# A change to a kernel

A Trainium2 kernel in Tile. Each change is traced through the code before it is run; then its result is given, and at the end why.

## The inputs

From the reference program:

~~~python
D_MODEL = 1024
BATCH = 1
SEQ = 2048
DEPTH = 1
D_MIX = D_MODEL
D_RET = D_MIX // 2
D_POOL = D_MIX - D_RET
RET_HEADS = 8
RET_HEAD_DIM = D_RET // RET_HEADS
RET_CHUNK = 128
ROPE_BASE = 10000.0
POOL_WINDOWS = (2, 4, 8, 16)
POOL_GROUPS = len(POOL_WINDOWS)
POOL_GROUP_DIM = D_POOL // POOL_GROUPS
D_IN_PROJ = 4 * D_RET + D_POOL
N_EXPERTS = 32
TOP_K = 4
D_EXPERT = D_MODEL
SWIGLU_LIMIT = 7.0
SWIGLU_ALPHA = 1.702
PLE_DIM = 256
NORM_EPS = 1e-5
GN_EPS = 1e-5
D_MIX_2 = D_MODEL
ATTN_WIDTH = D_MIX_2 // 2
SSM_WIDTH = D_MIX_2 - ATTN_WIDTH
QK_NOPE_DIM = 128
QK_ROPE_DIM = 64
V_HEAD_DIM = 128
N_ATTN_HEADS = ATTN_WIDTH // V_HEAD_DIM
Q_RANK = D_MODEL // 4
KV_RANK = D_MODEL // 8
ROPE_THETA = 10000.0
Q_BLOCK = 128
SSM_GROUP_CH = 16
SSM_GROUPS = SSM_WIDTH // SSM_GROUP_CH
SSM_STATE = 64
DT_MIN = 1e-3
DT_MAX = 1e-1
EPS = 1e-6
SPLITS = (Q_RANK, KV_RANK, QK_ROPE_DIM, ATTN_WIDTH, SSM_WIDTH, SSM_WIDTH)
D_IN = sum(SPLITS)
_drawn_inputs = setup_inputs
def setup_inputs(seed=0):
    out = dict(first_inputs(seed))
    for name, value in second_inputs(seed + 1).items():
        if name != "x":
            out[name + "_2"] = value
    return out
def setup_inputs(seed=0):
    import zlib
    import numpy as np
    out = dict(_drawn_inputs(seed))
    spreads = {}
    factors = {'expert_b_gate_up': 4.244,
     'expert_b_down': 3.424,
     'norm_ple_w': 37.163,
     's5_lam_re_2': 200.0,
     'b_glu_2': 8.0,
     's5_lam_im_2': 30.176,
     's5_log_dt_2': 31.552,
     's5_b_re_2': 41.736,
     's5_b_im_2': 42.016,
     's5_c_re_2': 41.368,
     's5_c_im_2': 41.968}
    for name, (base, spread) in spreads.items():
        noise = np.random.default_rng([zlib.crc32(name.encode()), seed]).standard_normal(out[name].shape)
        drawn = base * np.exp(spread * noise) if base else spread * noise
        out[name] = __import__('jax').numpy.asarray(drawn.astype(out[name].dtype))
    for name, factor in factors.items():
        out[name] = (out[name] * factor).astype(out[name].dtype)
    return out
~~~

## The kernel

This version passes the check below. Parts that the changes do not touch are left out, as marked.

~~~python
import heapq
import math
from collections import deque
from contextlib import ExitStack
import numpy as np
import concourse.bacc as bacc
import concourse.bass as bass
import concourse.tile as tile
from concourse import mybir
from concourse.bass import ds
from concourse.bass_utils import run_bass_kernel_spmd
from concourse.masks import make_identity
# ... lines 13 to 24 left out
NE = 32
# ... lines 26 to 39 left out
CAPS = [312, 304, 296, 288, 288, 280, 280, 280, 280, 272, 272, 272, 272, 264, 264, 264] + [260] * 3 + [256] * 13
# ... lines 41 to 45 left out
def _const_table():
# ... lines 47 to 73 left out
    col[:32, 2] = CAPS
# ... lines 75 to 78 left out
class G:
    def __init__(self):
        self.tick, self.seq, self.queue = 0, 0, []
    def later(self, n, f):
        self.seq += 1
        heapq.heappush(self.queue, (self.tick + n, self.seq, f))
# ... lines 85 to 88 left out
    def steps(self, n, gen):
        def go():
            for _ in gen:
                self.later(n, go)
                break
        go()
    def drain(self):
        while self.queue:
            self.tick = max(self.tick, self.queue[0][0])
            heapq.heappop(self.queue)[2]()
def cst(S, name, rows=128):
# ... lines 100 to 103 left out
    S.nc.vector.tensor_tensor(lo, src, hi.bitcast(F32), op=OP.subtract)
# ... lines 105 to 109 left out
def piece(S, src, shape, g=None):
    nc = S.nc
    raw = S.wp.tile([128, 1024], F32, name="raw", bufs=S.wbufs[0])
    hi = S.wp.tile([128, 1024], F32R, name="whi", bufs=S.wbufs[1])
# ... lines 114 to 134 left out
def rsqrt(S, pool, v, k, out=None, tag="rs"):
# ... lines 136 to 151 left out
    S.nc.scalar.activation(junk, x, AF.Square, accum_out=out)
def rsqrt1(S, pool, v, out=None, tag="rm"):
# ... lines 154 to 168 left out
def row_rstd(S, pool, x, n, eps, out=None, tag="rm"):
# ... lines 170 to 174 left out
    return rsqrt1(S, pool, ss, out, tag=tag)
# ... lines 176 to 220 left out
def phase_a(S):
    nc, A, X = S.nc, S.A, S.X
    with ExitStack() as es:
        S.right = es.enter_context(ExitStack())
        c = S.right.enter_context(S.tc.tile_pool(name="a_c", bufs=1, side="right", reuse_waits="tile"))
        p = es.enter_context(S.tc.tile_pool(name="a_p", bufs=2, reuse_waits="tile"))
        S.ps = es.enter_context(S.tc.tile_pool(name="a_ps", bufs=2, space=PSUM, reuse_waits="tile"))
# ... lines 228 to 255 left out
        S.tt = (("rope1", 1), ("gn_d", 1), ("gn_sq", 1))
# ... lines 257 to 313 left out
        def block(b):
# ... lines 315 to 324 left out
            def u_done(t, ps):
                us[t] = p.tile([128, 512], F32, name="u", bufs=2)
                nc.scalar.mul(us[t], ps, rsA[:, b * 4 + t:b * 4 + t + 1])
                S.later(1, lambda: u_trans(t))
                if t == 3:
                    S.later(4, pool_start)
            def pool_start():
# ... lines 332 to 334 left out
                def run(g, fin):
                    if fin is not None:
                        fin()
                    if g < 4:
                        nf = pool_group(b, g, uT)
                        S.later(3, lambda: run(g + 1, nf))
# ... lines 341 to 366 left out
            def q_done(t, ps):
                q = p.tile([128, 512], F32, name="qt", bufs=3)
                rope(t, ps, "decq", q)
                S.later(2 + 4 * t, lambda: ret_t(b * 4 + t, q, k4[t], v4[t], g4[t]))
            def ret_t(i, q, k, v, sg):
# ... lines 372 to 377 left out
                S.later(1, lambda: ret_s(i, qT, kT, k, v, sg))
            def ret_s(i, qT, kT, k, v, sg):
# ... lines 380 to 389 left out
                S.later(2, lambda: ret_y(i, qT, k, v, sg, Sm))
            def ret_y(i, qT, k, v, sg, Sm):
# ... lines 392 to 423 left out
                S.later(6, lambda: ret_o(i, sg))
# ... lines 425 to 433 left out
            if b < 3:
                xs = {}
                for t in range(4):
                    i = b * 4 + 4 + t
                    S.later((2, 6, 16, 20)[t], lambda i=i: xs.__setitem__(i, norm(i)))
                    S.later((8, 12, 30, 31)[t], lambda i=i: trans(i, xs[i]))
# ... lines 440 to 444 left out
        S.drain()
def phase_b(S, p, hTs):
# ... lines 447 to 450 left out
    S.ones = c.tile([128, 128], F32, name="ones")
# ... lines 452 to 482 left out
    def post1(i, h):
# ... lines 484 to 499 left out
        S.later(3, lambda: post2(i, xm))
    def post2(i, xm):
# ... lines 502 to 508 left out
        S.later(1, lambda: post3(i, xT))
    def post3(i, xT):
# ... lines 511 to 535 left out
        S.later(1, lambda: post4(i, oh, m, macc, e4, pr))
# ... lines 537 to 539 left out
    def post4(i, oh, m, macc, e4, pr):
        ps = S.ps.tile([128, NE], F32, name="ret", bufs=2)
        nc.tensor.matmul(ps, S.ones, macc, start=True, stop=False)
# ... lines 543 to 548 left out
        for k in range(4):
            sc = nc.gpsimd.indirect_dma_start(
                out=X["list"], out_offset=bass.IndirectOffsetOnAxis(ap=dst[:, k:k + 1], axis=0),
# ... lines 552 to 568 left out
    for b in range(4):
        hh = [[None, None] for _ in range(4)]
        def done(q, b=b, hh=hh):
            def f(t, ps):
# ... lines 573 to 577 left out
                if q == 1:
                    S.later(1 + 2 * t, lambda h=hh[t]: post1(i, h))
            return f
        chunk(b, 0, done(0))
        for t in range(4):
            if b < 3:
                S.later((2, 4, 15, 16)[t], lambda i=b * 4 + 4 + t: load(i))
        if b == 3:
            for i in range(NT):
                S.later(2 + i if i < 8 else 8 + i, lambda i=i: p_turn(i))
# ... lines 588 to 590 left out
        S.xp = S.xs.enter_context(S.tc.tile_pool(name="c_x", bufs=1, side="right", reuse_waits="tile"))
        scr = p.tile([128, 2112], F32, name="sscr", tag="uT", bufs=1)
        S.steps(1, sort_experts(S, scr))
    S.later(14, sort)
    wp = A["ple_proj_w"][0].rearrange("(k p) f -> p k f", p=128)
# ... lines 596 to 607 left out
def empty_list(S, p):
# ... lines 609 to 616 left out
    lv = X["list"].rearrange("(p k c) o -> p k c o", p=128, k=4)
# ... lines 618 to 624 left out
def sort_experts(S, scr):
# ... lines 626 to 655 left out
    S.erow = c.tile([128, NE], I32, name="s_erow")
# ... lines 657 to 659 left out
    S.ecol = c.tile([NE, 1], I32, name="s_ecol")
# ... lines 661 to 672 left out
    S.nover = c.tile([1, 1], I32, name="s_nover")
# ... lines 674 to 690 left out
    S.ov = c.tile([1, 2, NOV], I32, name="s_ov")
    nc.vector.tensor_copy(S.ov[:, 0, :], ps[0:1, 0, :NOV])
    nc.vector.scalar_tensor_tensor(S.ov[:, 1, :], cst(S, "iota96", 1), 128.0, ps[0:1, 1, :NOV],
                                   op0=OP.mult, op1=OP.add)
    S.slots = {}
    start(S, 0)
def blocks(n):
    return [(o, min(128, n - o)) for o in range(0, n, 128)]
class Slot:
    pass
def fetch(S, s, entries):
    nc, X, p = S.nc, S.X, S.xp
    s.ent = p.tile([128, 3, 2], I32, name="ent", bufs=3)
    nb = len(blocks(s.n))
    nc.sync.dma_start(s.ent[:, :nb], entries.rearrange("(c p) o -> p c o", p=128))
    s.half = p.tile([128, 2, 3], I32, name="half", bufs=3)
    s.row = p.tile([128, 3], I32, name="row", bufs=3)
    nc.vector.tensor_scalar(s.row[:, :nb], s.ent[:, :nb, 0], float(T), None, op0=OP.min)
    for h in range(2):
        nc.vector.tensor_scalar(s.half[:, h, :nb], s.ent[:, :nb, 0], 2.0, float(h), op0=OP.mult, op1=OP.add)
    s.rows = []
    for b, (o, m) in enumerate(blocks(s.n)):
        r = p.tile([128, D], F32, name="rows", bufs=4)
        nc.gpsimd.indirect_dma_start(
            out=r[:m], out_offset=None, in_=X["xm"],
            in_offset=bass.IndirectOffsetOnAxis(ap=s.row[:m, b:b + 1], axis=0))
        s.rows.append(r)
def start(S, j):
    s = S.slots[j] = Slot()
    s.n = CAPS[j]
    s.e = S.nc.sync.value_load(S.erow[0:1, j:j + 1], min_val=0, max_val=NE - 1)
    fetch(S, s, S.X["list"][ds(s.e * LE, len(blocks(s.n)) * 128)])
def phase_c(S):
    nc, A, X = S.nc, S.A, S.X
    wg = A["expert_w_gate_up"][0]
    wd = A["expert_w_down"][0]
    with ExitStack() as es:
        p = es.enter_context(S.tc.tile_pool(name="c_p", bufs=2, reuse_waits="tile"))
        S.ps = es.enter_context(S.tc.tile_pool(name="c_ps", bufs=2, space=PSUM, reuse_waits="tile"))
        bgT = p.tile([128, 16, NE], F32, name="bgT", bufs=1)
        bdT = p.tile([128, 8, NE], F32, name="bdT", bufs=1)
        def biases():
            br = p.tile([NE, 2 * D], F32, name="br", bufs=1)
            nc.gpsimd.indirect_dma_start(
                out=br, out_offset=None, in_=A["expert_b_gate_up"][0],
                in_offset=bass.IndirectOffsetOnAxis(ap=S.ecol[:, 0:1], axis=0))
            bv = br.rearrange("e (f s) -> e s f", s=2)
            for s in range(2):
                ps = S.ps.tile([128, 512], F32, name="tp", bufs=2)
                for f in range(8):
                    nc.tensor.transpose(ps[:, f * NE:(f + 1) * NE], bv[:, s, f * 128:(f + 1) * 128],
                                        S.ident[:NE, :NE])
                nc.vector.tensor_scalar(bgT[:, s * 8:s * 8 + 8, :], ps[:, :8 * NE].rearrange("p (f e) -> p f e", e=NE),
                                        float(s), None, op0=OP.add)
            bd = p.tile([NE, D], F32, name="bd", tag="br", bufs=1)
            nc.gpsimd.indirect_dma_start(
                out=bd, out_offset=None, in_=A["expert_b_down"][0],
                in_offset=bass.IndirectOffsetOnAxis(ap=S.ecol[:, 0:1], axis=0))
            ps = S.ps.tile([128, 512], F32, name="tp", bufs=2)
            for f in range(8):
                nc.tensor.transpose(ps[:, f * NE:(f + 1) * NE], bd[:, f * 128:(f + 1) * 128], S.ident[:NE, :NE])
            nc.vector.tensor_copy(bdT, ps[:, :8 * NE].rearrange("p (f e) -> p f e", e=NE))
        def prepare(s, j):
            s.xT = (p.tile([128, 8, s.n], F32R, name="xTh", bufs=2), p.tile([128, 8, s.n], F32R, name="xTl", bufs=2))
            s.bias = (lambda f: bgT[:, f, j:j + 1], lambda f: bgT[:, 8 + f, j:j + 1])
            s.bd = lambda f: bdT[:, f, j:j + 1]
        def turn(s, b, q):
            o, m = blocks(s.n)[b]
            ps = S.ps.tile([128, 4, 128], F32, name="tp", bufs=2)
            for k in range(4):
                nc.tensor.transpose(ps[:, k, :m], s.rows[b][:m, (q * 4 + k) * 128:(q * 4 + k + 1) * 128],
                                    S.ident[:m, :m])
            split(S, s.xT[0][:, q * 4:q * 4 + 4, o:o + m], s.xT[1][:, q * 4:q * 4 + 4, o:o + m], ps[:, :, :m])
        def weights(src, deint):
            raw = S.wp.tile([128, 1024], F32, name="raw", bufs=S.wbufs[0])
            hi = S.wp.tile([128, 1024], F32R, name="whi", bufs=S.wbufs[1])
            lo = S.wp.tile([128, 1024], F32R, name="wlo", bufs=S.wbufs[1])
            nc.sync.dma_start(raw.rearrange("p (k f) -> p k f", k=4), src)
            rv = raw.rearrange("p (k f s) -> p k s f", k=4, s=2) if deint else \
                raw.rearrange("p (k s f) -> p k s f", k=4, s=2)
            h = hi.rearrange("p (k s f) -> p k s f", k=4, s=2)
# ... lines 772 to 784 stand in the diff
                            mm3(S, acc[g][:, :s.n], (h[:, k, g, :], lw[:, k, g, :]),
                                (s.xT[0][:, kk, :], s.xT[1][:, kk, :]), kk == 0, kk == 7)
                    if kh == 1:
                        swiglu(s, f, acc)
                    S.pump()
        def swiglu(s, f, acc):
            n = s.n
            g = p.tile([128, n], F32, name="swg")
            sg = p.tile([128, n], F32, name="sws")
            u = p.tile([128, n], F32, name="swu")
            bg, bu = s.bias
            nc.vector.tensor_scalar(g, acc[0][:, :n], bg(f), 7.0, op0=OP.add, op1=OP.min)
            nc.scalar.activation(sg, g, AF.Sigmoid, scale=1.702)
            nc.vector.tensor_scalar(u, acc[1][:, :n], bu(f), 8.0, op0=OP.add, op1=OP.min)
            nc.vector.scalar_tensor_tensor(u, u, -6.0, g, op0=OP.max, op1=OP.mult)
            nc.vector.tensor_mul(u, u, sg)
            split(S, s.aT[0][:, f, :], s.aT[1][:, f, :], u)
        def down(s, e):
            w = wd[ds(e, 1)].rearrange("o (k p) f -> p (o k) f", p=128)
            yT, adds = {}, []
            def back(h):
                for b, (o, m) in enumerate(blocks(s.n)):
                    ps = S.ps.tile([128, 512], F32, name="tp", bufs=2)
                    for k in range(4):
                        nc.tensor.transpose(ps[:m, k * 128:(k + 1) * 128], yT[h * 4 + k][:, o:o + m], S.ident)
                    y = p.tile([128, 512], F32, name="yrow", bufs=3)
                    nc.scalar.mul(y[:m], ps[:m], s.ent[:m, b, 1:2].bitcast(F32))
                    add = nc.gpsimd.indirect_dma_start(
                        out=X["h1"], out_offset=bass.IndirectOffsetOnAxis(ap=s.half[:m, h, b:b + 1], axis=0),
                        in_=y[:m], in_offset=None, compute_op=OP.add)
                    for a in adds:
                        S.tc.declare_no_dep(add.ins, a.ins, reason="an expert has no token twice")
                    adds.append(add)
            for d in range(4):
                acc = [S.ps.tile([128, 512], F32, name="acc", bufs=4) for _ in range(2)]
                for kh in range(2):
                    h, lw = weights(w[:, kh * 4:kh * 4 + 4, d * 256:(d + 1) * 256], False)
                    for g in range(2):
                        for k in range(4):
                            kk = kh * 4 + k
                            mm3(S, acc[g][:, :s.n], (h[:, k, g, :], lw[:, k, g, :]),
                                (s.aT[0][:, kk, :], s.aT[1][:, kk, :]), kk == 0, kk == 7)
                    if kh == 1:
                        for g in range(2):
                            t = p.tile([128, s.n], F32, name="yT", bufs=8)
                            nc.scalar.activation(t, acc[g][:, :s.n], AF.Identity, bias=s.bd(d * 2 + g))
                            yT[d * 2 + g] = t
                        if d % 2 == 1:
                            S.later(2, lambda d=d: back(d // 2))
                    S.pump()
# ... lines 835 to 856 stand in the diff
            s.n = 128
            e = nc.sync.value_load(S.ov[0:1, 0, ds(i, 1)], min_val=0, max_val=NE - 1)
            r = nc.sync.value_load(S.ov[0:1, 1, ds(i, 1)], min_val=0, max_val=(NE - 1) * LE + T)
            b2 = p.tile([128, 8, 2], F32, name="b2", bufs=1)
            nc.sync.dma_start(b2, A["expert_b_gate_up"][0][ds(e, 1)].rearrange("o (f p s) -> p (o f) s", p=128, s=2),
                              allow_slow_non_contiguous=True)
            b1 = p.tile([128, 8], F32, name="b1", bufs=1)
            nc.sync.dma_start(b1, A["expert_b_down"][0][ds(e, 1)].rearrange("o (f p) -> p (o f)", p=128),
                              allow_slow_non_contiguous=True)
            nc.vector.tensor_scalar(b2[:, :, 1], b2[:, :, 1], 1.0, None, op0=OP.add)
            s.bias = (lambda f: b2[:, f, 0:1], lambda f: b2[:, f, 1:2])
            s.bd = lambda f: b1[:, f:f + 1]
            fetch(S, s, X["list"][ds(r, 128)])
            s.xT = (p.tile([128, 8, s.n], F32R, name="xTh", bufs=2), p.tile([128, 8, s.n], F32R, name="xTl", bufs=2))
            for q in range(2):
                turn(s, 0, q)
# ... lines 873 to 878 stand in the diff
    for kp in range(nk // 2):
        wh, wl = piece(S, src(kp), (2, cols), None if g is None else g[:, kp * 2:kp * 2 + 2])
        for t in range(4):
            for k in range(2):
                kk = kp * 2 + k
                mm3(S, acc[t], (hT[t][0][:, kk, :], hT[t][1][:, kk, :]), (wh[:, k, :], wl[:, k, :]),
                    kk == 0, kk == nk - 1)
            if kp == nk // 2 - 1:
                done(t, acc[t])
            S.pump()
def phase_dz(S):
    nc, A, X = S.nc, S.A, S.X
    with ExitStack() as es:
        p = es.enter_context(S.tc.tile_pool(name="d_p", bufs=2, reuse_waits="tile"))
        S.ps = es.enter_context(S.tc.tile_pool(name="d_ps", bufs=2, space=PSUM, reuse_waits="tile"))
        h2 = X["h1"][0:2 * T].rearrange("(p i q) d -> p i (q d)", i=NT, q=2)
        wpg = A["ple_gate_w"][0].rearrange("(k p) f -> p k f", p=128)
        w_in = A["w_in_2"][0].rearrange("(k p) f -> p k f", p=128)
        w_uq = A["w_uq_2"][0].rearrange("(k p) (h d) -> p k h d", p=128, d=192)
        w_ukv = A["w_ukv_2"][0]
        hT, hh = {}, {}
        order(p, (("stg", 512, 4), ("go", D, 1), ("hTl", D, 8), ("hTh", D, 8, 4), ("zTh", 1536, 1), ("zTl", 1536, 1), ("zn", 512, 3),
                  ("kr", 64, 2), ("krh", 64, 2), ("rope2", 256, 1), ("kst", 512, 1), ("qr", 256, 2), ("qrs", 256, 2),
                  ("uqr_h", 512, 1), ("uqr_l", 512, 1), ("gz", 384, 1), ("cos", 512, 1), ("sin", 512, 1),
                  ("sins", D, 1), ("sq_j", 512, 1), ("g_fin", D, 1), ("hg", D, 1), ("sig", 512, 2), ("ppl", 512, 2),
                  ("h", D, 8)))
        rsD = p.tile([128, NT], F32, name="rsD", bufs=1)
        ssD = p.tile([128, NT], F32, name="ssD", bufs=1)
        ss1 = p.tile([128, NT], F32, name="ss1", bufs=1)
        ss2 = p.tile([128, NT], F32, name="ss2", bufs=1)
        rsZ = p.tile([128, NT], F32, name="rsZ", bufs=1)
        def accs(n):
            return [S.ps.tile([128, 512], F32, name="acc", bufs=4)[:, :n] for _ in range(4)]
        def turn(i, x):
            hi = p.tile([128, 8, 128], F32R, name="hTh", bufs=8)
            lo = p.tile([128, 8, 128], F32R, name="hTl", bufs=8)
            for q in range(2):
                ps = S.ps.tile([128, 4, 128], F32, name="tp", bufs=2)
                transposes(S, ps, x[:, q * 512:(q + 1) * 512], 4)
                split(S, hi[:, q * 4:q * 4 + 4, :], lo[:, q * 4:q * 4 + 4, :], ps)
            return hi, lo
        def d_prep(i):
            hh[i] = p.tile([128, D], F32, name="h", bufs=8)
            nc.gpsimd.dma_start(hh[i], h2[:, i, :])
            squares(S, p, hh[i], D, ssD[:, i:i + 1])
            if i % 4 == 3:
                g = slice(i - 3, i + 1)
                nc.vector.tensor_scalar(ssD[:, g], ssD[:, g], 1.0 / D, 1e-5, op0=OP.mult, op1=OP.add)
                rsqrt(S, p, ssD[:, g], 4, rsD[:, g])
        def d_turn(i):
            hT[i] = turn(i, hh[i])
        for t in range(4):
            d_prep(t)
        g_ple = columns(S, p, A["norm_ple_w"], "g_ple")
        for t in range(4):
            d_turn(t)
        gzc = columns(S, p, A["final_norm_w"].rearrange("(o f) -> o f", o=1), "gzc")
        g_pre = columns(S, p, A["pre_norm_g_2"], "g_pre")
        nc.vector.tensor_mul(gzc, gzc, g_pre)
        g_fin = p.tile([128, D], F32, name="g_fin", bufs=1)
        nc.sync.dma_start(g_fin, bcast_row(A["final_norm_w"], D))
        pos = load_positions(S, p, A["positions_2"], True)
        cos = p.tile([128, 16, 32], F32, name="cos", bufs=1)
        sin = p.tile([128, 16, 32], F32, name="sin", bufs=1)
        S.tt = (("sig", 2), ("ppl", 2), ("stg", 4))
        trig(S, p, pos, cos, sin)
        sins = p.tile([128, 16, 2, 32], F32, name="sins", bufs=1)
        nc.vector.tensor_scalar(sins[:, :, 0, :], sin, -1.0, None, op0=OP.mult)
        nc.vector.tensor_copy(sins[:, :, 1, :], sin)
        gz = p.tile([128, 384], F32, name="gz", bufs=1)
        nc.sync.dma_start(gz[:, 0:256], bcast_row(A["q_norm_g_2"], 256))
        nc.sync.dma_start(gz[:, 256:384], bcast_row(A["kv_norm_g_2"], 128))
        go = p.tile([128, D], F32, name="go", bufs=1)
        nc.sync.dma_start(go[:, 0:512], bcast_row(A["attn_out_g_2"], 512))
        nc.sync.dma_start(go[:, 512:1024], bcast_row(A["ssm_out_g_2"], 512))
        def d_done(b, q):
            def f(t, ps):
                i = b * 4 + t
                sg = p.tile([128, 512], F32, name="sig", bufs=2)
                pp = p.tile([128, 512], F32, name="ppl", bufs=2)
# ... lines 959 to 963 left out
                if q == 1:
                    S.later((2 if b == 0 else 20) + 4 * t, lambda: z_prep(i))
# ... lines 966 to 983 left out
        def z_turn(i):
            hT["z", i] = turn(i, hh[i])
# ... lines 986 to 1003 left out
        def c0_done(b):
            zT[b] = (p.tile([128, 3, 512], F32R, name="zTh", bufs=1), p.tile([128, 3, 512], F32R, name="zTl", bufs=1))
            def f(t, ps):
                zn = p.tile([128, 512], F32, name="zn", bufs=3)
                nc.scalar.activation(zn[:, 0:448], ps, AF.Copy, scale=rsZ[:, b * 4 + t:b * 4 + t + 1])
                S.later(1, lambda: c0_norm(b, t, zn))
            return f
        def c0_norm(b, t, zn):
# ... lines 1012 to 1026 left out
            S.later(4, lambda: z_t(b, t, zn))
# ... lines 1028 to 1048 left out
            wh = S.wp.tile([128, 1024], F32R, name="whi", bufs=S.wbufs[1])
# ... lines 1050 to 1105 left out
        def d_group(b):
            if b == 0:
                for t in range(4):
                    S.later((1, 6, 11, 16)[t], lambda i=4 + t: d_prep(i))
                    S.later((8, 14, 20, 26)[t], lambda i=4 + t: d_turn(i))
            else:
                for t in range(4):
                    S.later((4, 8, 12, 30)[t], lambda i=b * 4 - 4 + t: z_turn(i))
# ... lines 1114 to 1116 left out
        def z_group(b):
# ... lines 1118 to 1120 left out
            if b < 2:
                for t in range(4):
                    i = b * 4 + 8 + t
                    S.later((40, 44, 48, 52)[t], lambda i=i: d_prep(i))
                    S.later((46, 50, 54, 60)[t], lambda i=i: d_turn(i))
            elif b == 2:
                for t in range(4):
                    S.later((8, 16, 24, 32)[t], lambda i=12 + t: z_turn(i))
            ch(0, 448, c0_done(b))
            S.later(10, lambda b=b: S.steps(1, heads(b)))
# ... lines 1131 to 1142 left out
        S.drain()
# ... lines 1144 to 1164 left out
        raw = p.tile([32, 2, 64], F32, name="v5_raw", bufs=1)
# ... lines 1166 to 1284 left out
            raw = p.tile([128, 2, 64], F32, name="v5_craw", bufs=1)
# ... lines 1286 to 1346 left out
            dg = p.tile([16, 4, 16], F32, name="v5_dg", bufs=1)
# ... lines 1348 to 1352 left out
def s5_main(S, p):
# ... lines 1354 to 1380 left out
    for e8 in range(4):
        XS = [p.tile([128, 8, 128], F32, name="m5_X%d" % c, bufs=1) for c in range(2)]
        UG = []
        for c4 in (2 * e8, 2 * e8 + 1):
# ... lines 1385 to 1395 left out
            for g2 in range(2):
                ps = S.ps.tile([128, 4, 128], F32, name="s5", bufs=S.s5bufs)
# ... lines 1398 to 1403 left out
            for c in range(2):
                ps = S.ps.tile([128, 4, 128], F32, name="s5", bufs=S.s5bufs)
# ... lines 1406 to 1452 left out
        for c4 in (2 * e8, 2 * e8 + 1):
# ... lines 1454 to 1469 left out
            for g2 in range(2):
                ps = S.ps.tile([128, 2, 256], F32, name="s5", bufs=S.s5bufs)
# ... lines 1472 to 1483 left out
def phase_att(S):
    nc, A, X = S.nc, S.A, S.X
    scale = 192.0 ** -0.5
    with ExitStack() as es:
        p = es.enter_context(S.tc.tile_pool(name="e_p", bufs=2, reuse_waits="tile"))
        S.ps = es.enter_context(S.tc.tile_pool(name="e_ps", bufs=2, space=PSUM, reuse_waits="tile"))
        S.s5bufs = 1
        order(p, (("mx", 4, 2), ("nm", 1, 2), ("dn", 4, 2), ("rd", 1, 6), ("ph", 512, 3), ("pl", 512, 3), ("P", 512, 12),
                  ("ot", 256, 1), ("a2", 256, 2), ("vh", 512, 6), ("vl", 512, 6), ("ld", 512, 2), ("qh", 512, 2),
                  ("ql", 512, 2), ("krT", T, 1), ("kh", 512, 6), ("kl", 512, 6)))
        krT = p.tile([128, T], F32R, name="krT", bufs=1)
        early = dict(name="ld", tag="P", bufs=12)
        def load(src, hname, lname, bufs, kw=dict(name="ld", bufs=2)):
# ... lines 1497 to 1503 left out
        def load_k(h, c, *kw):
            return load(X["kT"][h, :, c * 512:(c + 1) * 512], "kh", "kl", 6, *kw)
# ... lines 1506 to 1517 left out
        K, V, Q = {}, {}, {}
        Q[0, 0] = load_q(0, 0)
        for c in range(4):
            ld = p.tile([128, 512], F32, **early)
            nc.sync.dma_start(ld, X["krT"][:, c * 512:(c + 1) * 512])
            nc.scalar.activation(krT[:, c * 512:(c + 1) * 512], ld, AF.Copy)
            K[0, c] = load_k(0, c, early)
        tq, mq = deque(), deque()
        def pv(h, b, P, rden):
            R = {}
            def turn(s):
                ps = S.ps.tile([128, 2, 2, 128], F32, name="tp", bufs=2)
                for kk in range(2):
                    kt = s * 2 + kk
                    for t in range(2):
                        nc.tensor.transpose(ps[:, kk, t, :], P[t][kt // 4][:, (kt % 4) * 128:(kt % 4 + 1) * 128], S.ident)
                ph = p.tile([128, 2, 256], F32R, name="ph", bufs=3)
                pl = p.tile([128, 2, 256], F32R, name="pl", bufs=3)
                split(S, ph, pl, ps.rearrange("p k t q -> p k (t q)"))
                return lambda: mult(s, ph, pl)
            def mult(s, ph, pl):
                if s == 0:
                    R["o"] = S.ps.tile([128, 256], F32, name="o", bufs=1)
                o = R["o"]
                for kk in range(2):
                    kt = s * 2 + kk
                    vs = slice((kt % 4) * 128, (kt % 4 + 1) * 128)
                    vh, vl = V[h, kt // 4]
                    mm3(S, o, (vh[:, vs], vl[:, vs]), (ph[:, kk, :], pl[:, kk, :]), kt == 0, kt == 15)
                if s == 7:
                    ot = p.tile([128, 256], F32, name="ot", bufs=1)
                    nc.scalar.activation(ot, o, AF.Copy)
                    S.later(1, lambda: out(ot))
            def out(ot):
                ps = S.ps.tile([128, 2, 2, 128], F32, name="tp", bufs=2)
                transposes(S, ps[:, 0], ot, 2)
                a2 = p.tile([128, 2, 128], F32, name="a2", bufs=2)
                for t in range(2):
                    nc.scalar.mul(a2[:, t, :], ps[:, 0, t, :], rden[t])
                nc.gpsimd.dma_start(X["ag"][b * 2:b * 2 + 2, :, 0, h * 128:(h + 1) * 128].rearrange("i p d -> p i d"), a2)
            for s in range(8):
                tq.append(lambda s=s: turn(s))
        def step():
            if tq:
                mq.append(tq.popleft()())
            if mq and (len(mq) > 2 or not tq):
                mq.popleft()()
            S.pump()
        def background():
            yield from s5_main(S, S.sp)
            yield from f_prep(S)
        S.later(18, lambda: S.steps(1, background()))
        for h in range(4):
            for b in range(8):
                nh, nb = (h, b + 1) if b < 7 else (h + 1, 0)
                P, rden = [], []
                for t in range(2):
                    Sc = [S.ps.tile([128, 512], F32, name="sc%d" % c, bufs=1) for c in range(4)]
                    mx = p.tile([128, 4], F32, name="mx", bufs=2)
                    qh, ql = Q[h, b]
                    ts, tr = slice(t * 128, (t + 1) * 128), slice(256 + t * 128, 256 + (t + 1) * 128)
                    for c in range(4):
                        kh, kl = K[h, c]
                        cs = slice(c * 512, (c + 1) * 512)
                        mm3(S, Sc[c], (qh[:, ts], ql[:, ts]), (kh, kl), True, False)
                        nc.tensor.matmul(Sc[c], qh[:, tr], krT[:, cs], start=False, stop=False)
                        nc.tensor.matmul(Sc[c], ql[0:64, tr], krT[0:64, cs], start=False, stop=True)
                        nc.vector.tensor_reduce(mx[:, c:c + 1], Sc[c], axis=AX.X, op=OP.max)
                        if c in (1, 2):
                            step()
                    nm = p.tile([128, 1], F32, name="nm", bufs=2)
                    nc.vector.tensor_reduce(nm, mx, axis=AX.X, op=OP.max)
                    nc.vector.tensor_scalar(nm, nm, -scale, None, op0=OP.mult)
                    dn = p.tile([128, 4], F32, name="dn", bufs=2)
                    pt = []
                    for c in range(4):
                        pt.append(p.tile([128, 512], F32, name="P", bufs=12))
                        nc.scalar.activation(pt[c], Sc[c], AF.Exp, bias=nm[:, 0:1], scale=scale, accum_out=dn[:, c:c + 1])
                        if c % 2:
                            step()
                    rd = p.tile([128, 1], F32, name="rd", bufs=6)
                    nc.vector.tensor_reduce(rd, dn, axis=AX.X, op=OP.add)
# ... lines 1600 to 1607 stand in the diff
                    if h < 3 and b >= 6:
                        c = (b - 6) * 2 + t
                        K[h + 1, c] = load_k(h + 1, c)
                if h < 3 and b >= 6:
                    for c in ((b - 6) * 2, (b - 6) * 2 + 1):
                        V[h + 1, c] = load_v(h + 1, c)
                pv(h, b, P, rden)
        while tq or mq:
            step()
        S.drain()
def gelu(S, i):
    nc = S.nc
    y = S.sp.tile([128, 2, 512], F32, name="gl", tag="m5_u", bufs=2)
    y, t = y[:, 0], y[:, 1]
    nc.sync.dma_start(y, S.X["ys"][i])
    nc.scalar.activation(t, y, AF.Square)
    nc.vector.tensor_scalar(t, t, 0.044715, 1.0, op0=OP.mult, op1=OP.add)
    nc.vector.tensor_mul(t, t, y)
    nc.scalar.activation(t, t, AF.Sigmoid, scale=2.0 * math.sqrt(2.0 / math.pi))
    g = S.sp.tile([128, 512], F32, name="ge", bufs=4)
    nc.vector.tensor_mul(g, y, t)
    S.F["ge", i] = g
def gelu_turn(S, i, tag, bufs):
    hi = S.sp.tile([128, 4, 128], F32R, name="gTh", bufs=3)
    lo = S.sp.tile([128, 4, 128], F32R, name="gTl", bufs=3)
    ps = S.ps.tile([128, 4, 128], F32, name=tag, bufs=bufs)
    transposes(S, ps, S.F["ge", i], 4)
    split(S, hi, lo, ps)
    S.F["gT", i] = hi, lo
def w_out_row(S, k, hi, lo):
    raw = S.sp.tile([128, D], F32, name="w_raw", tag="m5_u", bufs=2)
    S.nc.sync.dma_start(raw, S.A["w_out_2"][0, k * 128:(k + 1) * 128, :])
    split(S, hi, lo, raw)
    S.F["wo", k] = hi, lo
def f_prep(S):
    nc, A, sp = S.nc, S.A, S.sp
    S.F = {}
    w_glu = A["w_glu_2"][0].rearrange("(k p) f -> p k f", p=128)
    for j in range(2):
        raw = sp.tile([128, 2, 512], F32, name="w_raw", tag="m5_u", bufs=2)
        nc.sync.dma_start(raw, w_glu[:, 2 * j:2 * j + 2, :])
        hi = sp.tile([128, 2, 512], F32R, name="wgh", tag="m5_U", bufs=2)
        lo = sp.tile([128, 2, 512], F32R, name="wgl", tag="m5_X%d" % j, bufs=1)
        yield
        split(S, hi, lo, raw)
        for k in range(2):
            S.F["wg", 2 * j + k] = hi[:, k], lo[:, k]
        yield
    S.F["g_post"] = sp.tile([128, D], F32, name="g_post", tag="m5_ys", bufs=2)
    nc.sync.dma_start(S.F["g_post"], bcast_row(A["post_norm_g_2"], D))
    S.F["bgl"] = sp.tile([128, 512], F32, name="bgl", tag="m5_ys", bufs=2)
    nc.sync.dma_start(S.F["bgl"], bcast_row(A["b_glu_2"], 512))
    for j in range(2):
        hi = sp.tile([128, 2, D], F32R, name="woh", tag="m5_w", bufs=4)
        lo = sp.tile([128, 2, D], F32R, name="wol", tag="m5_w", bufs=4)
        for k in range(2):
            w_out_row(S, 2 * j + k, hi[:, k], lo[:, k])
            yield
            yield
    for i in range(4):
        gelu(S, i)
        yield
    for i in range(3):
        yield
        gelu_turn(S, i, "s5", 1)
def phase_f(S):
    nc, A, X, F = S.nc, S.A, S.X, S.F
    with ExitStack() as es:
        p = es.enter_context(S.tc.tile_pool(name="f_p", bufs=2, reuse_waits="tile"))
        S.ps = es.enter_context(S.tc.tile_pool(name="f_ps", bufs=2, space=PSUM, reuse_waits="tile"))
        order(p, (("sg", 512, 2), ("mo", D, 3), ("hg", D, 2), ("mix", D, 3), ("hTh", D, 2), ("hTl", D, 2), ("fj", 512, 1),
                  ("ag", 1536, 3), ("woh", D, 4), ("wol", D, 4)))
        def load(name, src, n=512, bufs=2):
            t = p.tile([128, n], F32, name=name, bufs=bufs)
            nc.sync.dma_start(t, src)
            return t
        def rstd(x):
            ss = p.tile([128, 1], F32, name="ra_ss", bufs=4)
            j = p.tile([128, 512], F32, name="fj", bufs=1)
            nc.scalar.activation(j, x, AF.Square, accum_out=ss)
# ... lines 1688 to 1695 left out
        def glu(i):
            ps = S.ps.tile([128, 512], F32, name="acc", bufs=2)
            for k in range(4):
                mm3(S, ps, [x[:, k, :] for x in F["gT", i]], F["wg", k], k == 0, k == 3)
# ... lines 1700 to 1762 left out
SCRATCH = {
    "mixT": [NT, 128, 8, 128], "h1": [2 * TR, 512], "xm": [T + 1, D], "list": [NE * LE, 2], "pp": [NT, 128, D], "x2": [NT, 128, D],
# ... lines 1765 to 1769 left out
    S.tc, S.nc, S.A = tc, tc.nc, A
    S.wbufs = (3, 3)
    S.es = ExitStack()
    S.cp = S.es.enter_context(tc.tile_pool(name="cst", bufs=1))
    S.ident = S.cp.tile([128, 128], F32, name="ident")
    make_identity(S.nc, S.ident)
    S.cst = S.cp.tile([128, CST.shape[1]], F32, name="cstt")
    S.nc.sync.dma_start(S.cst, A["cst"])
    S.rs1 = S.cp.tile([128, NT], F32, name="rs1")
def order(p, tags):
    for name, n, bufs, *first in tags:
        for _ in range(first[0] if first else bufs):
# ... lines 1782 to 1784 left out
    S.wp = es.enter_context(S.tc.tile_pool(name="wp", bufs=3, reuse_waits="tile"))
    return es
def whole(tc, A):
    S = G()
    setup(S, tc, A)
    dp = S.es.enter_context(tc.tile_pool(name="dram", bufs=1, space=DRAM))
    S.X = {n: dp.tile(s, I32 if n == "list" else F32, name="x_" + n) for n, s in SCRATCH.items()}
# ... lines 1792 to 1805 left out
def kernel(**inputs):
# ... lines 1807 to 1809 left out
    A = {n: nc.dram_tensor(n, v.shape, mybir.dt.from_np(v.dtype), kind="ExternalInput").ap() for n, v in arrays.items()}
    A["out"] = nc.dram_tensor("out", (1, T, D), F32, kind="ExternalOutput").ap()
# ... lines 1812 to 1815 left out
~~~

## The check

Each version is built for the chip and then run in the instruction-level simulator with its race detector on. The run must end, and the outputs must be finite and agree with the reference within bounds. A version can fail by a data race, a semaphore race, a deadlock, NaN or inf, wrong values, a read of memory that it has not written, or a refusal by the build. The simulator fills memory that was never written with NaN and refuses most reads of bytes that still belong to an earlier tile. Tile gives a tile its slot at its first write; tiles of one tag take their slots in the order in which the code first writes them, while other ready work may be reordered; a deadlock over slots is found when the kernel is built.

## Change 1, to the kernel above

~~~diff
--- before.py
+++ after.py
@@ -772,13 +772,14 @@
             lw = lo.rearrange("p (k s f) -> p k s f", k=4, s=2)
             split(S, h, lw, rv)
             return h, lw
-        def gate_up(s, e):
+        def gate_up(s, e, first=()):
             w = wg[ds(e, 1)].rearrange("o (k p) f -> p (o k) f", p=128)
             s.aT = (p.tile([128, 8, s.n], F32R, name="aTh", bufs=1), p.tile([128, 8, s.n], F32R, name="aTl", bufs=1))
+            ready = list(first)
             for f in range(8):
                 acc = [S.ps.tile([128, 512], F32, name="acc", bufs=4) for _ in range(2)]
                 for kh in range(2):
-                    h, lw = weights(w[:, kh * 4:kh * 4 + 4, f * 256:(f + 1) * 256], True)
+                    h, lw = ready.pop(0) if ready else weights(w[:, kh * 4:kh * 4 + 4, f * 256:(f + 1) * 256], True)
                     for g in range(2):
                         for k in range(4):
                             kk = kh * 4 + k
@@ -835,22 +836,8 @@
         def s5():
             S.steps(3, s5_prep(S, es.enter_context(S.tc.tile_pool(name="c_s5", bufs=1, reuse_waits="tile"))))
         slots = S.slots
-        prepare(slots[0], 0)
-        for i in range(len(blocks(CAPS[0])) * 2):
-            turn(slots[0], i // 2, i % 2)
-        S.later(1, biases)
-        for j in range(NE):
-            if j + 1 < NE:
-                S.later(1, lambda j=j: start(S, j + 1))
-                for i in range(len(blocks(CAPS[j + 1])) * 2):
-                    if i == 0:
-                        S.later(8, lambda j=j: prepare(slots[j + 1], j + 1))
-                    S.later(8 + 2 * i, lambda j=j, i=i: turn(slots[j + 1], i // 2, i % 2))
-            if j == 1:
-                S.later(2, s5)
-            gate_up(slots[j], slots[j].e)
-            down(slots[j], slots[j].e)
-        S.drain()
+        w0 = wg[ds(slots[0].e, 1)].rearrange("o (k p) f -> p (o k) f", p=128)
+        ready = [weights(w0[:, kh * 4:kh * 4 + 4, 0:256], True) for kh in range(2)]
         n = nc.values_load(S.nover[0:1, 0:1], min_val=0, max_val=NOV)
         with S.tc.For_i(0, n, 1) as i:
             s = Slot()
@@ -873,6 +860,22 @@
             gate_up(s, e)
             down(s, e)
             S.drain()
+        prepare(slots[0], 0)
+        for i in range(len(blocks(CAPS[0])) * 2):
+            turn(slots[0], i // 2, i % 2)
+        S.later(1, biases)
+        for j in range(NE):
+            if j + 1 < NE:
+                S.later(1, lambda j=j: start(S, j + 1))
+                for i in range(len(blocks(CAPS[j + 1])) * 2):
+                    if i == 0:
+                        S.later(8, lambda j=j: prepare(slots[j + 1], j + 1))
+                    S.later(8 + 2 * i, lambda j=j, i=i: turn(slots[j + 1], i // 2, i % 2))
+            if j == 1:
+                S.later(2, s5)
+            gate_up(slots[j], slots[j].e, ready if j == 0 else ())
+            down(slots[j], slots[j].e)
+        S.drain()
 def perm(ap):
     return ap.rearrange("(p t) d -> p t d", t=16)
 def dense(S, hT, cols, acc, src, nk, done, g=None):
@@ -1600,8 +1603,8 @@
                     nc.vector.reciprocal(rd, rd)
                     P.append(pt)
                     rden.append(rd[:, 0:1])
-                    if h == b == t == 0:
-                        for c in range(4):
+                    if h == b == 0:
+                        for c in (2 * t, 2 * t + 1):
                             V[0, c] = load_v(0, c)
                     if t == 0 and nh < 4:
                         Q[nh, nb] = load_q(nh, nb)
~~~

### Trace

1. The diff, in order.
 - `gate_up` gains `first=()`. `ready = list(first)` is popped before `weights` is called. Tags: `raw`, `whi`, `wlo` in `S.wp`.
 - The main loop over the 32 experts moves behind the `For_i` over overflow blocks. Two `weights` calls for expert 0 (`f = 0`, `kh = 0, 1`) come before it. This touches `xTh/xTl`, `aTh/aTl`, `ent`, `half`, `row`, `rows`, PSUM `tp` and `acc`, the list in DRAM, `h1`, and the callback queue of `S`.
 - After the `For_i` the main loop is as before, except that expert 0 gets `ready`.
 - In attention, `V[0, c]` is loaded as two chunks per `t` instead of four at `t == 0`. Tags `vh`, `vl`, `ld`.

2. Do the prefetched weights match what they replace? For expert 0, `w0[:, kh * 4:kh * 4 + 4, 0:256]` is the old slice at `f = 0`: `f * 256:(f + 1) * 256` gives 0:256. Both build from `wg[ds(e, 1)]` with `slots[0].e`. Pop 1 serves `f=0, kh=0`, pop 2 serves `f=0, kh=1`; from `f=1` on `ready` is empty and `weights` is called. In the loop `gate_up(s, e)` has an empty `ready`, and in `j = 1..31` the argument is `()`. Each pair is popped once, so nothing is consumed twice. The values agree.

3. Who writes `slots[0]` and its register before the first read? `sort_experts` ends in `S.slots = {}` and `start(S, 0)`, which does the `value_load` and `fetch`. The earlier code also used `slots[0]` at the top of this region, so the callback has already run. The register is read again after the loop, for the `f >= 1` weights; the body's `e` and `r` are separate `value_load` results, and register allocation is automatic.

4. Slots of `whi` and `wlo`. `S.wbufs = (3, 3)` in `setup`; whether a left-out line changes it is not visible. Taking 3: the two prefetched pairs are written by `split` before the loop and read by `mm3` after it, so 2 of 3 slots of each tag stay held through the body. `raw` is read only by `split`, so its slots come free at once.
 The body writes 16 pairs in `gate_up` and 8 in `down`, 24 in all. Does pair 2 wait on a prefetched pair, whose readers are after the loop? That would be a cycle if slots went strictly in rotation. Slots are allocated from a free pool, with a wait where none is free.
 First trip: pair 1 takes the third slot, the 8 `mm3` calls of its `kh` read it, and it is released. Pair 2's `split` waits for those matmuls, which precede it in the code and need no later pair. Pair 12 and pair 24 (the last of `down`) go the same way. One free slot suffices, because every pair's last reader precedes the next pair's first write. The cost is lost overlap, without a cycle, provided the pool may hand out the same slot repeatedly.

5. Other tags held over the loop by expert 0. `CAPS[0] = 312` gives blocks 128, 128, 56: 3 of 4 `rows`, 1 of 3 `ent`, 1 of 3 `half`, 1 of 3 `row`. The body has `s.n = 128`, one block: it takes the 4th `rows` slot, and a second `ent`, `half` and `row`. `turn(s, 0, q)` for q = 0, 1 reads its `rows` and it is freed within the body. After the loop `turn(slots[0], ...)` frees the three rows before `start(S, 1)` needs 3 more (304 gives 3 blocks). The counts fit.

6. Shapes. The first `xTh` written is now 128 wide and the next 312 wide, where the 128 wide one used to come last. Does the tag's slot grow? Slots of a tag are sized to the maximum over its tiles, so 8 * 312 * 4 = 9984 bytes per partition holds whichever comes first. The same covers `aTh`, `swg`, `sws`, `swu` and `yT`. The set of tags and their maxima is unchanged, so the space total does not grow.

7. The removed barrier: `S.drain()` stood before the `For_i`. Could a callback still be queued when the body is traced, so that its work is emitted inside a runtime loop? `phase_b(S, p, hTs)` takes phase A's pool (`tag="uT"` comes from there) and the tail of `phase_a` is `S.drain()`. The call itself is in left-out lines, but that signature and the `uT` tag place it before that drain. `biases`, `start` and `s5` are queued only after the `For_i`. The body's own `back` callbacks are emptied by its final `S.drain()`. Nothing leaks in on the printed lines.

8. Bias tiles. The body uses `b1` and `b2`, loaded from DRAM, not `bgT/bdT`, so it does not need `biases` to have run. After the loop `S.later(1, biases)` fires at the first `S.pump()` of expert 0 (`kh = 0`), before `swiglu` at `kh = 1`. The use of `ready` leaves the number of pumps unchanged.

9. DRAM order. Overflow adds into `h1` now come before the main adds. The Trainium skill warns that an accumulating DMA beside another access to the same bytes loses writes unless the earlier semaphore is waited for. On `h1`, `declare_no_dep` covers only `adds`, local to one `down`, where tokens are distinct. Between two `down` calls, and between the body and expert 0, no dependency is removed, so Tile orders them by the `h1` tile. The sum's order changes only by rounding. `list` and `xm` are complete before the loop: their writers are in phases A and B, and the body's reads go through the same tracked tiles as `start(S, 0)`. `S.ov` and `S.nover` are written by `sort_experts`, before the drain.

10. PSUM. `tp` 2 and `acc` 4 are empty at the loop's entry: the prefetch uses none, and `turn(slots[0])` is now behind the loop. Each accumulation group starts with `kk == 0`. No bank is added.

11. Attention hunk. At h = b = 0, t = 0 loads c = 0, 1 and t = 1 loads c = 2, 3. The first reader is `vh, vl = V[h, kt // 4]` in `mult`, queued by `pv(0, 0, ...)` after the `t` loop; until then `tq` is empty, so the `step()` calls do not reach it. All four keys exist by then. Four of six `vh/vl` slots are in use, and the next loads are at b >= 6. `Q[0, 1]` now loads between the pairs; each staging tile appears to be read right after its load, though the body of `load` is left out.

12. Weighing. No certain fault was found. The riskiest new access is the pair of `whi/wlo` tiles held over the `For_i`; it closes because `h, lw = ready.pop(0) if ready else weights(...)` keeps one pair live at a time in the body and the third slot is free. If the pool rotated strictly, or if an unseen line lowered `wbufs` to 2, the build would find a slot deadlock; that is the main residual risk. The forecast is a pass.

Verdict before the run: it passes the check (chance of passing: 70 in 100).

### Result

The version deadlocked.

~~~text
DeadlockException: Deadlock detected!
Tile whi_8699 (needed by I-8632, BassTileLoopBlock from kernel.py::842) is waiting for a slot of tag 'whi' (without tag= or offset=, a tile's tag is its name) of pool 'wp' (bufs=3); only 2 of that tag's slots are held (by whi_8607, whi_8613), but this control-flow block can't start until as many are free as its body uses.
Tile v5_raw_10815 (needed by I-10816, InstDMACopy from kernel.py::1169) is waiting for a slot of tag 'v5_raw' (without tag= or offset=, a tile's tag is its name) of pool 'c_s5' (bufs=1); all of that tag's slots are held by v5_raw_10705.
Tile bd_9652 (needed by I-9655, InstDMACopy from kernel.py::746) is waiting for a slot of tag 'br' of pool 'c_p' (bufs=1); all of that tag's slots are held by br_9628.
Tile v5_craw_11701 (needed by I-11702, InstDMACopy from kernel.py::1289) is waiting for a slot of tag 'v5_craw' (without tag= or offset=, a tile's tag is its name) of pool 'c_s5' (bufs=1); all of that tag's slots are held by v5_craw_11695.
Tile v5_dg_17747 (needed by I-17748, InstTensorTensor from kernel.py::1351) is waiting for a slot of tag 'v5_dg' (without tag= or offset=, a tile's tag is its name) of pool 'c_s5' (bufs=1); all of that tag's slots are held by v5_dg_14725.
Tile v5_b0_18033 (needed by I-18034, InstDMACopy from kernel.py::1302) is waiting for a slot of tag 'v5_b0' (without tag= or offset=, a tile's tag is its name) of pool 'c_s5' (bufs=2); all of that tag's slots are held by v5_b0_11873, v5_b0_14895.
Tile v5_b1_18036 (needed by I-18037, InstDMACopy from kernel.py::1302) is waiting for a slot of tag 'v5_b1' (without tag= or offset=, a tile's tag is its name) of pool 'c_s5' (bufs=2); all of that tag's slots are held by v5_b1_11876, v5_b1_14898.
If the tiles on a line above must be live at the same time, raise bufs= for their tag or give some of them another tag.
  line 1815, in kernel: with tile.TileContext(nc, schedule_with_timeline_sim=True) as tc:
~~~

## Trying a fix

Line one: whi_8699, in the For_i block, lacks slots. whi_8607 and whi_8613 hold 2 of bufs=3, and the block cannot start until as many slots are free as its body uses. The body writes 24 pairs, so it likely claims all 3; one is free. The holders come from the two weights(w0[...]) calls and are last read by expert 0's mm3 after the loop: a cycle, set off by the ready = [...] line. wlo has the same count. The v5 and br lines likely follow from this stall. The prefetched pairs need storage that the body does not claim. Of xTh and xTl, bufs=2 each, the body writes one tile apiece. The spare slot's 9984 bytes per partition hold both halves' 8192, so neither new space nor a larger wp is needed.

~~~diff
--- before.py
+++ after.py
@@ -762,8 +762,10 @@
                                     S.ident[:m, :m])
             split(S, s.xT[0][:, q * 4:q * 4 + 4, o:o + m], s.xT[1][:, q * 4:q * 4 + 4, o:o + m], ps[:, :, :m])
-        def weights(src, deint):
+        def weights(src, deint, pair=None):
             raw = S.wp.tile([128, 1024], F32, name="raw", bufs=S.wbufs[0])
-            hi = S.wp.tile([128, 1024], F32R, name="whi", bufs=S.wbufs[1])
-            lo = S.wp.tile([128, 1024], F32R, name="wlo", bufs=S.wbufs[1])
+            if pair is None:
+                pair = (S.wp.tile([128, 1024], F32R, name="whi", bufs=S.wbufs[1]),
+                        S.wp.tile([128, 1024], F32R, name="wlo", bufs=S.wbufs[1]))
+            hi, lo = pair
             nc.sync.dma_start(raw.rearrange("p (k f) -> p k f", k=4), src)
             rv = raw.rearrange("p (k f s) -> p k s f", k=4, s=2) if deint else \
@@ -838,5 +840,7 @@
         slots = S.slots
         w0 = wg[ds(slots[0].e, 1)].rearrange("o (k p) f -> p (o k) f", p=128)
-        ready = [weights(w0[:, kh * 4:kh * 4 + 4, 0:256], True) for kh in range(2)]
+        h0 = p.tile([128, 2, 1024], F32R, name="wh0", tag="xTh", bufs=2)
+        l0 = p.tile([128, 2, 1024], F32R, name="wl0", tag="xTl", bufs=2)
+        ready = [weights(w0[:, kh * 4:kh * 4 + 4, 0:256], True, (h0[:, kh], l0[:, kh])) for kh in range(2)]
         n = nc.values_load(S.nover[0:1, 0:1], min_val=0, max_val=NOV)
         with S.tc.For_i(0, n, 1) as i:
~~~

All whi and wlo slots are free at the loop's entry, and raw is freed by split. The body takes the second xTh and xTl slot, which slots[0] takes next; slots[1] gets the prefetch slot, last read at f=0, kh=1, before its prepare. The tags' maxima stay 9984 bytes. The new risk is a block that claims both slots of a tag for one tile, or a hidden fault after the build, such as a register or an ordering across the loop. A pass is likelier. Chance of passing: 77 in 100.

The patched version passed the check.

The pass confirms that the build no longer deadlocks once the two pairs leave `whi` and `wlo`; it was not run on a chip. It does not show how many slots the body claims, or test the attention hunk alone. The patch cures the fault and keeps the prefetch. It gives up a spare slot of `xTh` and `xTl` until expert 0 has read the prefetched pairs.

## Why change 1 failed

A runtime loop is entered as one block: Tile starts it only when each tag has as many free slots as the body uses, and a slot whose last reader can run only after the loop cannot come free first. The rule comes from the message's own wording. Before the change the loop stood after the main loop's `S.drain()`, with no weight tile still to be read.

On a chip. The build stops while the instructions are being ordered, so no program exists and nothing reaches a chip.

The trace in hindsight. Step 4 found the right place, the slots held through the body. It then concluded "One free slot suffices, because every pair's last reader precedes the next pair's first write." That treats the body's tiles as allocated one by one, as in straight-line code. Whether a runtime loop is scheduled that way was never asked. Step 12 repeats the error, naming only strict rotation or a lower `wbufs` as ways to a deadlock; neither was needed.

Step 5 set the free slots of `rows`, `ent`, `half` and `row` against one tile of each in the body, which is the kind of count that step 4 lacked. Its verdict stands, since the patched version also holds expert 0's `rows`, `ent` and `half` over the loop and passes. Its slip is `row`: the printed code reads `s.row` only in `fetch`, so nothing behind the loop holds that tile.

To carry over. When a change keeps a tile live across a Tile `For_i`, count the tag's free slots at the loop's entry against what the body uses as a whole; reuse of one slot inside the body does not show that the block can start.
